# A change to a kernel

A Trainium2 kernel in Tile for eight cores. Each change is traced through the code before it is run; then its result is given, and at the end why.

## The inputs

From the reference program:

~~~python
D_MODEL = 1024
BATCH = 1
SEQ = 256
DEPTH = 2
CTX_LEN = 256
GRID_W = 64
EPS = 1e-6
CONV_W = D_MODEL // 4
CONV_K = 31
MLSTM_DH = 64
MLSTM_W = D_MODEL // 4
MLSTM_HEADS = MLSTM_W // MLSTM_DH
MLSTM_CHUNK = 64
DIFF_DH = 64
DIFF_DV = 2 * DIFF_DH
DIFF_W = D_MODEL // 2
DIFF_HEADS = DIFF_W // DIFF_DV
MIX_W = CONV_W + MLSTM_W + DIFF_W
Q_BLOCK = 128
ROPE_BASE = 10000.0
AXIS_ROT = DIFF_DH // 2
IN_SIZES = (2 * CONV_W, MLSTM_W, MLSTM_W, MLSTM_W, MLSTM_W, 4 * MLSTM_HEADS, 2 * DIFF_HEADS * DIFF_DH, 2 * DIFF_HEADS * DIFF_DH, DIFF_W)
IN_W = sum(IN_SIZES)
PEER_HEADS = 8
PEER_DK = 128
N_KEYS = 128
N_EXPERTS = N_KEYS * N_KEYS
PEER_TOPK = 16
TOKEN_BLOCK = 128
kernel_name = "hybrid_conv_mlstm_diffattn_peer_block"
_drawn_inputs = setup_float32
def setup_float32(seed: int = 0) -> dict:
    key = jax.random.key(0)
    ks = jax.random.split(key, 24)
    f32 = jnp.float32
    def nrm(k, shape, scale):
        return jax.random.normal(k, shape, f32) * scale
    gate_offset = jnp.array([0.0, 3.0, 0.0, 3.0], f32)[None, :, None]
    return {
        "x": nrm(ks[0], (BATCH, SEQ, D_MODEL), 1.0),
        "c": nrm(ks[1], (BATCH, D_MODEL), 1.0),
        "ctx": nrm(ks[2], (BATCH, CTX_LEN, D_MODEL), 1.0),
        "c_ctx": nrm(ks[3], (D_MODEL,), 1.0),
        "ada_w": nrm(ks[4], (DEPTH, D_MODEL, 6 * D_MODEL), 0.5 * D_MODEL ** -0.5),
        "ada_b": nrm(ks[5], (DEPTH, 6 * D_MODEL), 0.02),
        "norm1_g": 1.0 + nrm(ks[6], (DEPTH, D_MODEL), 0.02),
        "norm2_g": 1.0 + nrm(ks[7], (DEPTH, D_MODEL), 0.02),
        "w_in": nrm(ks[8], (DEPTH, D_MODEL, IN_W), D_MODEL ** -0.5),
        "conv_w": nrm(ks[9], (DEPTH, CONV_K, 1, CONV_W), CONV_K ** -0.5),
        "conv_b": nrm(ks[10], (DEPTH, CONV_W), 0.02),
        "conv_ln_g": 1.0 + nrm(ks[11], (DEPTH, CONV_W), 0.02),
        "conv_ln_b": nrm(ks[12], (DEPTH, CONV_W), 0.02),
        "mlstm_gate_b": gate_offset + nrm(ks[13], (DEPTH, 4, MLSTM_HEADS), 0.5),
        "mlstm_norm_g": 1.0 + nrm(ks[14], (DEPTH, MLSTM_DH), 0.02),
        "diff_lambda": nrm(ks[15], (DEPTH, 4, DIFF_DH), 0.1),
        "diff_norm_g": 1.0 + nrm(ks[16], (DEPTH, DIFF_DV), 0.02),
        "w_out": nrm(ks[17], (DEPTH, MIX_W, D_MODEL), MIX_W ** -0.5),
        "peer_wq": nrm(ks[18], (DEPTH, D_MODEL, PEER_HEADS * PEER_DK), D_MODEL ** -0.5),
        "peer_keys": nrm(ks[19], (DEPTH, PEER_HEADS, 2, N_KEYS, PEER_DK // 2), (PEER_DK // 2) ** -0.5),
        "peer_u": nrm(ks[20], (DEPTH, N_EXPERTS, D_MODEL), D_MODEL ** -0.5),
        "peer_v": nrm(ks[21], (DEPTH, N_EXPERTS, D_MODEL), PEER_HEADS ** -0.5),
        "final_g": 1.0 + nrm(ks[22], (D_MODEL,), 0.02),
    }
def setup_float32(seed=0):
    import zlib
    import numpy as np
    out = dict(_drawn_inputs(seed))
    spreads = {}
    factors = {'norm1_g': 5.138,
     'norm2_g': 4.378,
     'conv_b': 7.519,
     'conv_ln_g': 8.0,
     'conv_ln_b': 8.0,
     'mlstm_norm_g': 8.0,
     'diff_lambda': 8.0,
     'diff_norm_g': 7.298,
     'final_g': 2.828}
    for name, (base, spread) in spreads.items():
        noise = np.random.default_rng([zlib.crc32(name.encode()), seed]).standard_normal(out[name].shape)
        drawn = base * np.exp(spread * noise) if base else spread * noise
        out[name] = jnp.asarray(drawn.astype(out[name].dtype))
    for name, factor in factors.items():
        out[name] = (out[name] * factor).astype(out[name].dtype)
    return out
def setup_inputs():
    return {k: jnp.asarray(v).astype(jnp.bfloat16) for k, v in setup_float32(0).items()}
~~~

## The kernel

This version passes the check below. Parts that the changes do not touch are left out, as marked.

~~~python
import math
import numpy as np
import ml_dtypes
from concourse import mybir
import concourse.bass as bass
from concourse.kernels.custom_comms.mesh import (
    tile_mesh_allgather_device,
    tile_mesh_alltoall_device,
)
A = mybir.AluOpType
AF = mybir.ActivationFunctionType
AX = mybir.AxisListType
# ... lines 13 to 88 left out
def _kernel(tc, ins, outs):
# ... lines 90 to 94 left out
    with tc.sbuf_pool(name="cp", bufs=1) as C, tc.sbuf_pool(name="wp", bufs=1) as W, \
# ... lines 96 to 132 left out
        def mod_begin(l):
            modT[l] = C.tile([128, 48, 2], f32, name="modT%d" % l)
            begin([modT[l][:].rearrange("p (r c) v -> p r (c v)", r=8)])
        mod_begin(0)
# ... lines 137 to 148 left out
        def load_ada(l, q, gate=None):
            t = wt([128, 4, 768], bf, "ada", "GR", 2)
            ada[l, q] = t
            if gate is not None:
                gate(t[0:1, 0, 0:1])
            ld(out=t[:], in_=ins["ada_w"][l, 512 * q:512 * q + 512, :].rearrange("(k p) c -> p k c", p=128))
        load_ada(0, 0)
        ld(out=xin[0:32, :], in_=ins["ctx"][0, :, :])
        ld(out=xin[32:64, :], in_=ins["x"][0, :, :])
        load_ada(0, 1)
# ... lines 159 to 195 left out
        def load_win(l):
# ... lines 197 to 210 left out
            def rest(gate=None):
                if gate is not None:
                    gate(w[0:1, 0, 320:321])
# ... lines 214 to 237 left out
        code = pkt[:, 680:734].bitcast(i32)
        em = pkt[:, 734:798].bitcast(bf)
        mkt = pkt[:, 798:1054].bitcast(bf).rearrange("p (j t) -> p j t", j=2)
        def after(ap):
            return lambda dst: G.tensor_copy(dst, ap)
        keyr = [None, None]
        def load_keys(l):
            keyr[l] = wt([128, 8, 2, 64], bf, "keyr", "keyr")
            for p_ in range(2):
                ld(out=keyr[l][:, :, p_, :], in_=ins["peer_keys"][l, :, p_, :, :].rearrange("h n d -> n h d"))
        wo = [None, None]
        wq = {}
        def load_wo(l, gate=None):
# ... lines 251 to 256 left out
            if gate is not None:
                gate(a[0:1, 0, 0:1])
# ... lines 259 to 261 left out
        def load_wq(l, gate=None):
            for q in range(2):
                t = wt([128, 4, 1024], bf, "wq", WQ_TAG[l][q])
                if gate is not None and q == 0:
                    gate(t[0:1, 0, 0:1])
                for z in range(2):
                    r0 = 512 * q + 256 * z
                    ld(out=t[:, 2 * z:2 * z + 2, :],
                       in_=ins["peer_wq"][l, r0:r0 + 256, :].rearrange("(k p) c -> p k c", p=128))
                wq[l, q] = t
        WQ_TAG = (("X1", "X2"), ("X3", "X1"))
        H_TAG = (("X1", "X2"), ("X3", "X1"))
        V_TAG = (("X4", "X5", "X1", "X2"), ("X4", "X5", "X3", "X1"))
        Vq = {}
        def load_v(l, q, gate=None):
            t = wt([128, 16, 256], bf, "Vw", V_TAG[l][q])
            if gate is not None:
                gate(t[0:1, 0, 0:1])
            for z in range(2):
                ld(out=t[:, 8 * z:8 * z + 8, :],
                   in_=ins["peer_v"][l, 1024 * z:1024 * z + 1024, 256 * q:256 * q + 256].rearrange("(i p) d -> p i d", p=128))
            Vq[l, q] = t
# ... lines 284 to 295 left out
        def u_load4(l, tag, gate=None):
            i = uld[l]
            ublk.update(range(i, i + 4))
            st = wt([128, 4, 1024], bf, "ustx", tag)
            if gate is not None:
                gate(st[0:1, 0, 0:1])
            for z in range(2):
                r0 = 128 * i + 256 * z
                ld(out=st[:, 2 * z:2 * z + 2, :],
                   in_=ins["peer_u"][l, r0:r0 + 256, :].rearrange("(i p) d -> p i d", p=128))
            for z in range(4):
                ust[l, i + z] = st[:, z, :]
            uld[l] += 4
        def u_fill(l, n, engs="VS"):
            for _ in range(n):
                i = unext[l]
                if i >= 16:
                    return
                if UT[l] is None:
                    UT[l] = wt([128, 8, 2048], bf, "UT", "UT")
                u_load(l, i + 1)
                unext[l] += 1
                pt = pu(bf, 1024)
                for k in range(8):
                    T.transpose(pt[:, 128 * k:128 * k + 128], ust[l, i][:, 128 * k:128 * k + 128], ident[:])
                dst = UT[l][:, :, 128 * i:128 * i + 128]
                src = pt[:].rearrange("p (k j) -> p k j", k=8)
                if engs[i % len(engs)] == "V":
                    V.tensor_copy(dst, src)
                else:
                    S.activation(dst, src, AF.Copy)
                if i not in ublk:
                    u_load(l, uld[l] + 1)
# ... lines 329 to 391 left out
        def mod_mm(l):
            pm = pu()
            for ct in range(6):
                for k in range(8):
                    T.matmul(pm[:, 4 * ct:4 * ct + 4], lhsT=ada[l, k // 4][:, k % 4, 128 * ct:128 * ct + 128],
                             rhs=s4[:, :, k], start=(k == 0), stop=(k == 7))
            mod = modc[l]
            pv = pm[:, 0:24].rearrange("p (c v) -> p c v", v=4)
            V.tensor_tensor(mod[:], pv[:, :, 0:2], bc(abT[:, 6 * l:6 * l + 6].unsqueeze(2), [128, 6, 2]), A.add)
            V.tensor_tensor(mod[:], pv[:, :, 2:4], mod[:], A.add)
            gather([mod[:].rearrange("p c v -> p (c v)")])
# ... lines 403 to 410 left out
        def make_A(l, which=(0, 1)):
            for q, (nm, lst, m) in enumerate((("n1", A1, 1), ("n2", A2, 4))):
                if q not in which:
                    continue
                t = C.tile([128, 2, 8], f32, name="A_%s%d" % (nm, l))
                V.scalar_tensor_tensor(t[:], mchunk(l, m), 1.0, bc(vcol(nm, l, 8).unsqueeze(1), [128, 2, 8]),
                                       A.add, A.mult)
                lst[l] = t
# ... lines 419 to 431 left out
        mod_mm(0)
        make_wif(0)
        gate = after(modc[0][0:1, 0, 0:1])
        gate(pkt[0:1, 0:1])
# ... lines 436 to 484 left out
        def make_keys(l):
            KT[l] = wt([128, 8, 128], bf, "KT", "KT")
            kp = pu(bf, 1024)
            for h in range(8):
                T.transpose(kp[:, 128 * h:128 * h + 128], keyr[l][:, h, :, :].rearrange("p a d -> p (a d)"), ident[:])
            S.activation(KT[l][:], kp[:].rearrange("p (h n) -> p h n", h=8), AF.Copy)
# ... lines 491 to 519 left out
        make_A(0, (0,))
        mod_hl(xnv, 2, 0, A1[0], mchunk(0, 0), hs0[:, 0], hs0[:, 1])
        gather([hs0[:, a, hf].rearrange("p k u -> p (k u)") for hf in range(2) for a in range(2)])
        win_rest(after(hs0[0:1, 1, 1, 7, 31:32]))
# ... lines 524 to 526 left out
        make_A(0, (1,))
# ... lines 528 to 546 left out
        def snd_begin(s):
            if s.l not in srt:
                srt[s.l] = wt([128, 4, 8, 4, 32], f16, "sr", "GS", 2)
            s.snd, s.rcv = srt[s.l][:, 2 * s.hf], srt[s.l][:, 2 * s.hf + 1]
            begin([s.rcv.rearrange("p r a t -> p r (a t)")])
# ... lines 552 to 625 left out
        def m_scan2(s):
            c0 = s.c0
            Bn, c_, nf, nb, ze, init, keep = s.scan
            V.tensor_tensor_scan(nf, c_, ze, init(2), A.max, A.max)
            V.tensor_tensor_scan(nb[:, ::-1], c_[:, ::-1], ze, init(3), A.max, A.max)
            keep(2, nf[:, 255:256])
            keep(3, nb[:, 0:1])
            if s.q:
                nfs = fh()
                S.mul(nfs[32:64, :], nf[32:64, :], fl[32:64, 4:5])
                V.scalar_tensor_tensor(w2[32:64, c0:c0 + 256], nb[32:64, :], fl[32:64, 5:6], nfs[32:64, :], A.mult, A.add)
                s.mt = fh()
                V.scalar_tensor_tensor(s.mt[32:64, :], w2[32:64, c0:c0 + 256], -32.0, Bn[32:64, :], A.mult, A.add)
# ... lines 639 to 650 left out
        def m_soft(s):
            for i in range(2):
                mx = s.mx[i] = s.mxt[:, 4 * i:4 * i + 4]
                V.tensor_reduce(mx[:, 0:1], s.pS[i][:, 0:s.nk], AX.X, A.max)
                V.tensor_scalar(mx[:, 1:2], mx[:, 0:1], -0.125, None, A.mult)
            for i in range(2):
                s.pr[i] = fh(f16, 512)
                S.activation(s.pr[i][:, 0:s.nk], s.pS[i][:, 0:s.nk], AF.Exp, scale=0.125, bias=s.mx[i][:, 1:2],
                             accum_out=s.mx[i][:, 2:3])
# ... lines 660 to 766 left out
        def t_stat(s):
# ... lines 768 to 770 left out
            rq = s.rcv.rearrange("p (q r) a t -> p q r a t", q=2)
# ... lines 772 to 776 left out
            rv = s.rcv.rearrange("p (h s) a t -> p h s a t", s=2)
# ... lines 778 to 793 left out
        def t_mix(s):
# ... lines 795 to 836 left out
        def t_out(s):
            l, mix = s.l, s.mix
            py = ps()
            for ks in ((4, 5, 6, 7), (2, 3), (0, 1)):
                for d in range(8):
                    for k in ks:
                        T.matmul(py[:, NT * d:NT * d + NT], lhsT=wo[l][k // 4][:, k % 4, 128 * d:128 * d + 128], rhs=mix[:, k, :],
                                 start=(k == 4 and d == 0), stop=(k == 1 and d == 7))
            resid(s, py[:, 0:256].rearrange("p (k u) -> p k u", k=8), 2)
            _tap("xm%d%d" % (l, s.hf), xT[:, s.hf])
        def h2_begin(s):
            if s.l == 0:
                if 0 not in h2Tt:
                    h2Tt[0] = wt([128, 2, 8, 8, 32], f16, "h2T", "X3")[:]
                s.h2T = h2Tt[0][:, s.hf]
            else:
                s.h2T = slot9([128, 8, 8, 32], f16, "h2T", "W0")
            begin([s.h2T.rearrange("p r k u -> p r (k u)")])
        def h2_send(s):
            s.h2 = wt([128, 2, 1, 8, 32], f16, "h2", "h2", 2)
            modnorm(xT[:, s.hf:s.hf + 1], 1, s.hf, A2[s.l], mchunk(s.l, 3), s.h2[:, 0], s.h2[:, 1])
            gather([s.h2[:, 0, 0].rearrange("p k u -> p (k u)")])
        HG, NG, HK = 2, 4, 32
        def gr_begin(s):
            s.GR = wt([128, 8, 16, 32], f16, "GRt", "GR", 2)
            begin([s.GR[:].rearrange("p r i u -> p r (i u)")])
        def e_begin(s):
            t = ACT_TAG[s.l, s.hf]
            s.act = wt([128, 16, 256], f16, "act", t)[:] if t == "B2a" else slot9([128, 16, 256], f16, "act", t)
            s.uh, s.gl, s.raw = 0, 0, True
        def H(s, n, eng="S"):
            for _ in range(n):
                i = s.uh
                if i >= 16:
                    return
                s.uh += 1
                while unext[s.l] <= i:
                    u_fill(s.l, 1, "VS")
                pH = ps()
                for k in range(8):
                    T.matmul(pH[:, 0:256].rearrange("p (r u) -> p r u", r=8), lhsT=UT[s.l][:, k, 128 * i:128 * i + 128],
                             rhs=s.h2T[:, :, k, :], start=(k == 0), stop=(k == 7))
                if s.raw:
                    if eng[i % len(eng)] == "S":
                        S.activation(s.act[:, i, :], pH[:, 0:256], AF.Copy)
                    else:
                        V.tensor_copy(s.act[:, i, :], pH[:, 0:256])
                else:
                    S.activation(s.act[:, i, :], pH[:, 0:256], AF.Gelu)
        def gelu(s, n):
            while s.gl < s.uh:
                e = min(s.gl + n, s.uh)
                S.activation(s.act[:, s.gl:e, :], s.act[:, s.gl:e, :], AF.Gelu)
                s.gl = e
            s.raw = False
        def e_q(s):
            l = s.l
            pq = ps()
            pqv = pq[:].rearrange("p (h a u) -> p h a u", a=2, u=32)
            for h in range(8):
                for k in range(8):
                    T.matmul(pqv[:, h], lhsT=wq[l, k // 4][:, k % 4, 128 * h:128 * h + 128], rhs=s.h2[:, :, 0, k, :],
                             start=(k == 0), stop=(k == 7))
            q32 = fh()
            qv = q32[:].rearrange("p (h u) -> p h u", u=32)
            S.activation(qv, pqv[:, :, 1, :], AF.Copy)
            V.tensor_tensor(qv, pqv[:, :, 0, :], qv, A.add)
            s.qh = qh = fh(f16, 512)
            S.activation(qh[:, 0:256], q32[:], AF.Copy)
            V.tensor_tensor(qh[:, 256:512], q32[:], qh[:, 0:256], A.subtract)
        def e_scores(s):
            l, qh = s.l, s.qh
            b = [ps(), ps()]
            s.psc = b
            for a in range(2):
                for hh in range(HG):
                    for g in range(NG):
                        h = HG * g + hh
                        for z in range(2):
                            T.matmul(s.psc[z][NT * g:NT * g + NT, 128 * hh:128 * hh + 128],
                                     lhsT=qh[64 * z:64 * z + 64, 256 * a + NT * h:256 * a + NT * h + NT],
                                     rhs=KT[l][64 * z:64 * z + 64, h, :],
                                     start=(a == 0 and hh == 0), stop=(a == 1 and hh == HG - 1))
# ... lines 920 to 926 left out
        def e_top(s):
            psc = s.psc
            st = sm(HG * 32)
            s.stv = stv = st[:].rearrange("p (h a k) -> p h a k", a=2, k=16)
            rows2 = []
            for z in range(2):
                en = fh()
                V.scalar_tensor_tensor(en[:].bitcast(i32).rearrange("p (r n) -> p r n", n=128),
                                       psc[z][:, 0:128 * HG].bitcast(i32).rearrange("p (r n) -> p r n", n=128), -128,
                                       bc(ion[:].unsqueeze(1), [128, HG, 128]), A.bitwise_and, A.bitwise_or)
                rows2 += [(st[:, 32 * r + 16 * z:32 * r + 16 * z + 16], en[:, 128 * r:128 * r + 128]) for r in range(HG)]
            top16(rows2)
            iti = sm(HG * 32, i32)
            V.tensor_scalar(iti[:], st[:].bitcast(i32), 127, None, A.bitwise_and)
            s.itx = itx = [fh(f16, 512) for _ in range(2)]
            itv = iti[:].rearrange("p (h a k) -> p h a k", a=2, k=16)
            for a in range(2):
                S.activation(itx[a][:].rearrange("p (j h k) -> p j h k", h=HG, k=16),
                             bc(itv[:, :, a, :].rearrange("p h j -> p j h").unsqueeze(3), [128, 16, HG, 16]), AF.Copy)
        def e_cand(s):
# ... lines 947 to 983 left out
                    o = X3[:, a, :] if nn == HK else eq[:, 0:nn]
                    V.tensor_tensor(o, eq[:, 0:nn], eq[:, nn:2 * nn], A.add)
                    nn //= 2
        def e_sel(s):
            _tap("X3%d%d" % (s.l, s.hf), s.X3[:])
            pid3 = pu()
            for q in range(3):
                for g in range(NG):
                    T.matmul(pid3[HK * g:HK * g + HK, NT * q:NT * q + NT], lhsT=s.X3[:, q, :],
                             rhs=id16[:, NT * g:NT * g + NT], start=True, stop=True)
            s.K3 = M.tile([128, 3, NT], f16, name="K3", tag="K3", bufs=2)
            V.tensor_copy(s.K3[:], pid3[:, 0:3 * NT].rearrange("p (q t) -> p q t", q=3))
        def wmul(s):
            for n0 in range(0, 16, 4):
                av = s.act[:, n0:n0 + 4, :].rearrange("p i (r u) -> p i r u", u=32)
                V.tensor_tensor(av, av, s.GR[:, :, n0:n0 + 4, :].rearrange("p r i u -> p i r u"), A.mult)
        def g_chunk(s, c4):
            if c4 == 0:
                s.GS = wt([128, 128, 32], f16, "GSt", "GS", 2)
            tb = 8 * c4
            Ae = fr(f16, 1024)
            Be = fr(f16, 1024)
            Av = Ae[:].rearrange("p (i t) -> p i t", t=8)
            Bv = Be[:].rearrange("p (i t) -> p i t", t=8)
            def kc(q):
                return bc(s.K3[:, q, tb:tb + 8].unsqueeze(1), [128, 128, 8])
            V.tensor_tensor(Av, kc(0), ix[:], A.is_equal)
            V.tensor_tensor(Bv, kc(1), ix[:], A.is_equal)
            V.tensor_tensor(Av, Av, kc(2), A.mult)
            s.AB = Av, Bv
        def g_mm(s, c4):
            Av, Bv = s.AB
            for b2 in range(2):
                pg = ps()
                for t in range(4):
                    T.matmul(pg[:, 128 * t:128 * t + 128], lhsT=Bv[:, :, 4 * b2 + t], rhs=Av[:, :, 4 * b2 + t],
                             start=True, stop=True)
                tt = 8 * c4 + 4 * b2
                S.activation(s.GS[:, :, tt:tt + 4].rearrange("p i t -> p t i"),
                             pg[:].rearrange("p (t i) -> p t i", t=4), AF.Copy)
        def g_send(s):
            a2a(s.GS[:].rearrange("p (s i) u -> p s (i u)", s=8))
        def pr_begin(q0, q1):
            PR = wt([128, 8, 2 * (q1 - q0), 32], f16, "PR", "GR", 2)
            begin([PR[:].rearrange("p r d t -> p r (d t)")])
            return PR
        def out_piece(s, qs, fill=()):
            nd = 2 * len(qs)
            q0 = min(qs)
            PO = wt([128, 8, nd, 32], f16, "PO", "GS", 2)
            for q in qs:
                for d in range(2):
                    pd = ps()
                    for i in range(16):
                        T.matmul(pd[:, 0:256], lhsT=Vq[s.l, q][:, i, 128 * d:128 * d + 128],
                                 rhs=s.act[:, i, :], start=(i == 0), stop=(i == 15))
                    dst = PO[:, :, 2 * (q - q0) + d, :]
                    src = pd[:, 0:256].rearrange("p (s u) -> p s u", u=32)
                    if d % 2 == 0:
                        V.tensor_copy(dst, src)
                    else:
                        S.activation(dst, src, AF.Copy)
            a2a(PO[:].rearrange("p s d t -> p s (d t)"))
        def in_piece(s, PR, q0, q1):
            nd = 2 * (q1 - q0)
            pdl = ps()
            for r in range(8):
                T.matmul(pdl[:, 0:32 * nd], lhsT=id16[:], rhs=PR[:, r].rearrange("p d t -> p (d t)"),
                         start=(r == 0), stop=(r == 7))
            resid(s, pdl[:, 0:32 * nd].rearrange("p (k u) -> p k u", u=32), 5, 2 * q0, 2 * q1)
        def next_begin(hf):
            t = wt([128, 8, 2, 8, 32], f16, "hT", H_TAG[1][0] if hf == 0 else "X1")
            hTt[1, hf] = t
            begin([t[:, :, a].rearrange("p r k u -> p r (k u)") for a in range(2)])
        def next_h(hf):
            hs = wt([128, 2, 1, 8, 32], f16, "hs1", "h2", 2)
            modnorm(xT[:, hf:hf + 1], 1, hf, A1[1], mchunk(1, 0), hs[:, 0], hs[:, 1])
            gather([hs[:, a, 0].rearrange("p k u -> p (k u)") for a in range(2)])
        c, x = half(0, 0), half(0, 1)
        snd_begin(c)
# ... lines 1064 to 1069 stand in the diff
        p_qk(c)
        p_m(c)
        g_qk(c)
        m_scan(c)
        m_copy(c)
        m_scan2(c)
        m_scores(c)
        m_conv_in(c)
        p_if(x)
        m_soft(c)
        m_val(c)
        g_if(x)
        m_softn(c)
        p_qk(x)
        m_emt(c)
        m_weight(c, 0)
        m_trans(c)
        m_conv(c)
        m_out(c)
# ... lines 1089 to 1179 stand in the diff
        PRc = pr_begin(0, 4)
        u_load(1, 3)
        make_wif(1)
        out_piece(c, (2, 3, 0, 1))
        wmul(x)
        PRx = pr_begin(2, 4)
        out_piece(x, (2, 3))
        in_piece(c, PRc, 0, 4)
        next_begin(0)
        next_h(0)
        PRy = pr_begin(0, 2)
        ublk.clear()
        u_fill(1, 2, "VS")
        out_piece(x, (0, 1))
        c1 = half(1, 0)
        hv_begin(c1)
        p_if(c1)
        p_qk(c1)
        p_m(c1)
        in_piece(x, PRx, 2, 4)
        next_begin(1)
        g_if(c1)
        g_qk(c1)
        m_copy(c1)
        in_piece(x, PRy, 0, 2)
        next_h(1)
        _tap("xe0", xT[:])
        m_scan(c1)
        m_scan2(c1)
        m_val(c1)
        u_fill(1, 2, "VS")
        x1 = half(1, 1)
        gate = after(x1.hT[0:1, 7, 1, 7, 31:32])
        load_wo(1, gate)
        u_load4(1, "X4")
        u_load4(1, "X5")
        hv_begin(x1)
        snd_begin(x1)
        x = x1
        p_if(x)
        g_if(x)
        p_qk(x)
        g_qk(x)
        p_m(x)
        m_copy(x)
        m_rope(x)
        m_scan(x)
        m_scan2(x)
        m_val(x)
        m_scores(x)
        m_conv_in(x)
        m_soft(x)
        load_wq(1)
        u_fill(1, 3, "VS")
        m_emt(x)
        m_weight(x, 0)
        m_softn(x)
        m_weight(x, 2)
        m_trans(x)
        m_conv(x)
        m_out(x)
        m_out2(x)
        h2_begin(x)
        make_keys(1)
        u_fill(1, 3, "VS")
        t_stat(x)
        u_fill(1, 2, "VS")
        t_mix(x)
        t_out(x)
        h2_send(x)
        gr_begin(x)
        u_fill(1, 3, "VS")
        e_q(x)
        e_begin(x)
        gate = after(x.h2T[0:1, 7, 7, 31:32])
        load_v(1, 2, gate)
        load_v(1, 3)
        e_scores(x)
        H(x, 1)
        e_top(x)
        H(x, 3)
        e_cand(x)
        H(x, 2)
        e_sel(x)
        gelu(x, 16)
        for c4 in range(4):
            g_chunk(x, c4)
            H(x, 2)
            g_mm(x, c4)
        g_send(x)
        H(x, 16)
        load_v(1, 0)
        load_v(1, 1)
        S.preload_act_table_set("natural_log_exp_and_others")
        PR0 = pr_begin(2, 4)
        wmul(x)
# ... lines 1276 to 1298 left out
~~~

## The check

Each version is built for the chip and then run in the instruction-level simulator with its race detector on. The run must end, and the outputs must be finite and agree with the reference within bounds. A version can fail by a data race, a semaphore race, a deadlock, NaN or inf, wrong values, a read of memory that it has not written, or a refusal by the build. The simulator fills memory that was never written with NaN and refuses most reads of bytes that still belong to an earlier tile. Tile gives a tile its slot at its first write; tiles of one tag take their slots in the order in which the code first writes them, while other ready work may be reordered; a deadlock over slots is found when the kernel is built.

## Change 1, to the kernel above

~~~diff
--- before.py
+++ after.py
@@ -1064,6 +1064,8 @@
         hv_begin(c)
         gate = after(c.hT[0:1, 7, 1, 7, 31:32])
         load_wo(0, gate)
+        load_ada(1, 0)
+        load_ada(1, 1)
         hv_begin(x)
         p_if(c)
         g_if(c)
@@ -1089,91 +1091,85 @@
         p_m(x)
         g_qk(x)
         m_out2(c)
+        gate = after(c.rcv[0:1, 7, 3, 31:32])
+        load_wq(0, gate)
+        load_keys(0)
+        u_load4(0, "X4")
+        mod_begin(1)
         m_rope(x)
         m_scan(x)
-        m_scan2(x)
         make_small()
         m_copy(x)
         m_val(x)
         m_scores(x)
+        t_stat(c)
+        m_scan2(x)
+        mod_mm(1)
+        make_A(1)
+        h2_begin(c)
+        t_mix(c)
         m_conv_in(x)
+        t_out(c)
+        m_soft(x)
         m_emt(x)
+        make_keys(0)
         m_weight(x, 0)
-        m_soft(x)
-        u_fill(0, 1, "VS")
+        h2_send(c)
         snd_begin(x)
-        gate = after(c.rcv[0:1, 7, 3, 31:32])
-        load_wq(0, gate)
-        load_keys(0)
         m_weight(x, 2)
         m_softn(x)
-        t_stat(c)
         m_trans(x)
+        e_q(c)
         m_conv(x)
         m_out(x)
-        u_fill(0, 1, "VS")
+        e_scores(c)
         m_out2(x)
-        t_mix(c)
         gate = after(x.rcv[0:1, 7, 3, 31:32])
-        u_load4(0, "X4", gate)
-        u_load4(0, "X5")
-        h2_begin(c)
-        t_out(c)
-        make_keys(0)
-        h2_send(c)
-        t_stat(x)
-        gate = after(c.h2T[0:1, 7, 7, 31:32])
-        load_ada(1, 0, gate)
-        load_ada(1, 1)
-        load_v(0, 2)
-        load_v(0, 3)
+        u_load4(0, "X5", gate)
         h2_begin(x)
-        e_q(c)
-        t_mix(x)
+        u_fill(0, 2, "VS")
         e_begin(c)
         e_begin(x)
-        H(c, 2)
-        e_scores(c)
+        e_top(c)
+        H(c, 4)
+        t_stat(x)
+        H(c, 1)
+        e_cand(c)
+        t_mix(x)
+        H(c, 4)
         t_out(x)
         H(c, 2)
         h2_send(x)
-        e_top(c)
-        H(c, 4)
-        mod_begin(1)
-        H(c, 2)
+        e_sel(c)
+        gr_begin(c)
+        gate = after(x.h2T[0:1, 7, 7, 31:32])
+        load_v(0, 2, gate)
+        load_v(0, 3)
         e_q(x)
-        e_scores(x)
-        mod_mm(1)
-        make_A(1)
-        gate = after(x.h2T[0:1, 7, 7, 31:32])
-        load_v(0, 0, gate)
+        for c4 in range(4):
+            g_chunk(c, c4)
+            H(c, 1)
+            g_mm(c, c4)
+            if c4 == 1:
+                e_scores(x)
+        g_send(c)
+        gr_begin(x)
+        load_v(0, 0)
         load_v(0, 1)
         load_win(1)()
         load_keys(1)
-        gr_begin(c)
-        H(c, 4)
-        e_cand(c)
-        H(c, 2)
-        e_sel(c)
-        x.raw = True
-        for c4 in range(4):
-            g_chunk(c, c4)
-            H(x, 1)
-            g_mm(c, c4)
         e_top(x)
         e_cand(x)
-        g_send(c)
-        H(x, 3)
+        x.raw = True
+        H(x, 5)
         gelu(c, 8)
-        gelu(x, 16)
-        gr_begin(x)
-        H(x, 4)
+        wmul(c)
+        gelu(x, 8)
         e_sel(x)
         for c4 in range(4):
             g_chunk(x, c4)
             H(x, 2)
             g_mm(x, c4)
-        wmul(c)
         g_send(x)
         H(x, 16)
         S.preload_act_table_set("natural_log_exp_and_others")
~~~

### Trace

1. The diff, in order.
- Hunk 1: `load_ada(1, 0)` and `load_ada(1, 1)` move to just after `load_wo(0, gate)`. They use tag "GR", 2 slots.
- Hunk 2, top: `load_wq(0, gate)` (X1, X2), `load_keys(0)`, `u_load4(0, "X4")` (now ungated) and `mod_begin(1)` move up behind `m_out2(c)`.
- Hunk 2, mixer of x: `m_scan2(x)` and `m_soft(x)` change place. `t_stat(c)`, `t_mix(c)`, `t_out(c)`, `h2_begin(c)`, `h2_send(c)`, `mod_mm(1)`, `make_A(1)`, `make_keys(0)`, `e_q(c)` and `e_scores(c)` are interleaved with it.
- Two `u_fill(0, 1, "VS")` calls become one `u_fill(0, 2, "VS")`.
- Hunk 2, experts: `e_top(c)`, `e_cand(c)` and `e_sel(c)` move up. The `H(c, n)` calls are redistributed. The chunk loop holds `H(c, 1)` in place of `H(x, 1)`, and holds `e_scores(x)` at c4 == 1.
- Hunk 2, end: `H(x, 5)`, `gelu(c, 8)`, `wmul(c)` and `gelu(x, 8)` come before `e_sel(x)`. The later `wmul(c)` is gone.

2. Tag "GR". First writes run in the order ada(0,0), ada(0,1), ada(1,0), ada(1,1), GRt of c, GRt of x. Tile ada(1,0) needs ada(0,0) released; its reader is `mod_mm(0)`, which stands far above. GRt of c needs ada(1,0) released; its reader `mod_mm(1)` stands above `gr_begin(c)`. Each release precedes the next demand in the code, so this closes.

3. Exchange pairing: could a `begin` be met by the wrong send? The new order is `mod_begin(1)` / `mod_mm(1)` (its `gather`), `h2_begin(c)` / `h2_send(c)`, `snd_begin(x)` / `m_out2(x)`, `h2_begin(x)` / `h2_send(x)`, `gr_begin(c)` / `g_send(c)`, `gr_begin(x)` / `g_send(x)`. `m_out2` is left out, and is taken as the send of x because the `x.rcv` gate follows it. No `begin` is issued while another waits for its send, so the order of announcements matches the order of sends. The semaphores inside `begin` and `gather` are not printed.

4. Names moved earlier. `make_A(1)` reads `mchunk(1, m)`, which follows `mod_begin(1)` and `mod_mm(1)`. `h2_send(c)` reads `A2[0]`, made by `make_A(0, (1,))` at the top, and `xT` after `t_out(c)`. `e_scores(c)` reads `KT[0]`, created by `make_keys(0)`, which follows `load_keys(0)`. `e_q(c)` reads `wq[0, q]`, set by `load_wq(0, gate)`. `m_soft(x)` follows `m_scores(x)`. Whether `m_scores` reads anything that `m_scan2` sets is in left-out lines.

5. Tag "GS", from srt[0] on: srt[0], then GSt of c, then GSt of x. The third of these first writes needs srt[0] released. Its printed reads in `t_stat(x)` come before `g_chunk(x, 0)`. This closes.

6. Tags X1 and X2: `load_v(0, 2, gate)` stands before `e_q(x)`, yet takes the slot of `wq[0, 0]`, which `e_q(x)` still reads. Is that a cycle? The tile waits for the release of wq, which waits for `e_q(x)`. `e_q(x)` reads only `wq` and `s.h2`, written by `h2_send(x)` above, and runs on `T`, `S` and `V` while the gate's copy is on `G`, so it can run ahead of the waiting gate. No printed line makes `e_q(x)` depend on V. Not a cycle.

7. X4 and X5: `load_v(0, 0)` takes X4 once the four `ust` blocks there are transposed. These are consumed by `u_fill` inside `H`, which needs only UT and PSUM from `pu`. All the `H(c, ...)` calls stand above `load_v(0, 0)`, so the order is sound. The start of `uld[0]` lies in left-out lines, but dropping two early fills only shifts which blocks land in X4 and X5.

8. Expert loop of c: does `H` still cover all 16 blocks? `e_begin(c)` sets `s.uh = 0`. Each trip of `H` takes `i = s.uh`, adds one and writes `s.act[:, i, :]`.
- Old counts for c: 2 + 2 + 4 + 2 + 4 + 2 = 16.
- New counts: `H(c, 4)` covers i = 0..3; `H(c, 1)` covers i = 4; `H(c, 4)` covers i = 5..8; the kept `H(c, 2)` after `t_out(x)` covers i = 9, 10; the loop's `H(c, 1)` covers i = 11 at c4 = 0, i = 12 at c4 = 1, i = 13 at c4 = 2, and i = 14 at c4 = 3. That is 4 + 1 + 4 + 2 + 4 = 15.

9. Could a sixteenth trip stand elsewhere? The second hunk covers old lines 1089 to 1179 whole, and the printed text resumes at `PRc = pr_begin(0, 4)`. After the loop the only `H` calls in this hunk are `H(x, 5)`, the loop's `H(x, 2)` and `H(x, 16)`, all on x. `H` is the printed writer of `act` from the matmul; `gelu` and `wmul` work in place. `u_fill` writes only UT, so filling block 15 for x does not help c.

10. What follows for c.
- `gelu(c, 8)` loops while `s.gl < s.uh` with uh = 15: it covers 0..7, then 8..14. Block 15 is untouched.
- `wmul(c)` runs n0 = 0, 4, 8, 12. At n0 = 12, `av = s.act[:, 12:16, :]`, so the `V.tensor_tensor(av, av, ...)` reads `act[:, 15, :]`. That is 256 fp16 values, 512 bytes per partition, in each of 128 partitions.
- `out_piece(c, (2, 3, 0, 1))` would then use `rhs=s.act[:, i, :]` for i = 15.

The act tile of c is fresh from `e_begin(c)`, and no printed line has written its block 15. The bytes are either never written, so NaN, or still belong to an earlier user of that slot, so the read is refused. `slot9` and ACT_TAG are not printed, so which of the two cannot be said.

11. Half x: `H(x, 5)` gives 0..4, `gelu(x, 8)` covers those five and clears `raw`, the loop adds 8 (5..12) and `H(x, 16)` finishes 13..15 with Gelu fused. That is 16. The dropped `H` belongs only to c.

12. PSUM for `e_scores(x)` at c4 == 1: its two `ps()` tiles stay live until `e_top(x)`, while c4 = 2 and 3 take one `ps()` for `H` and two for `g_mm` each. The old code likewise held the two tiles of c across `H` and `t_out`. Only the pool size would decide more, and it is not shown. The Trainium skill's PSUM page makes bank × quadrant the unit that must be kept apart between engines, and nothing printed here puts two live tiles in one bank.

13. Weighing. The waits, tags and exchange order hold as far as printed. The count of `H(c)` is 15 on every schedule, and `wmul(c)` is the first reader of the missing sixteenth block. The forecast is that the run will stop on a read of memory that was not written, or that still holds an older tile, at `wmul(c)`. NaN or wrong output values are the lesser alternatives, should that read be let through.

Verdict before the run: it reads memory that it has not written, or goes out of bounds (chance of passing: 3 in 100).

### Result

The version read memory that it had not written, or went out of bounds.

~~~text
concourse.bass_interp.WorkerFailure: Worker process crashed during simulation: 2 (exit code 1), 3 (exit code 1), 4 (exit code 1), 5 (exit code 1), 6 (exit code 1), 7 (exit code 1)
Worker 2 raised RuntimeError: Attempt to read data for sbuf tensor act_1197 (id: 158) accessed memory that's potentially conflicting with
- win_160 (line 113, id: 23)
(The other workers' errors are in this exception's `raised`, and on stderr.)
~~~

## Trying a fix

Steps 8 to 10 hold. The message's `act_1197` is the `act` tile of half c (likely, since the name carries no half), whose block 15 no `H(c, n)` writes; the bytes that `wmul(c)` reads there still belong to `win_160`, the slot's earlier tile. One sixteenth trip has to stand before `gelu(c, 8)`.

~~~diff
--- before.py
+++ after.py
@@ -1153,4 +1153,5 @@
             if c4 == 1:
                 e_scores(x)
+        H(c, 1)
         g_send(c)
         gr_begin(x)
~~~

The counts for c become 4 + 1 + 4 + 2 + 4 + 1 = 16, so `gelu(c, 8)` covers 0..7 and 8..15, and `wmul(c)` and `out_piece` read written blocks. The new trip takes one more `ps()` tile while the two of `e_scores(x)` are live, as trips c4 = 2 and 3 already do, and fills block 15 of `UT` before `load_v(0, 0)`. Half x keeps its 16. The main risk is a second fault hidden in the reordered mixer or in left-out lines. Chance of passing: 83 in 100.

The patched version passed the check.

The run confirms that sixteen trips of `H` on c suffice; the patched version was not run on a chip. The patch cures the fault and gives up no part of the change. "has to stand before `gelu(c, 8)`" is too strict: after it `s.raw` is False, so a trip between it and `wmul(c)` would apply `AF.Gelu` itself. That `wmul(c)` is the refused reader is likely; the message names no instruction.

## Why change 1 failed

The rule is the check's own: most reads of bytes that still belong to an earlier tile are refused. Before the change the `H(c, n)` calls added up to the whole tile ahead of `wmul(c)`, the likely refused reader, since it is the first printed reader of the last block. By the code a chip would be harmed too (not run): that block would hold stale data, scaled by `s.GR` and summed into the output by `out_piece`.

The trace in hindsight. The forecast was right. Step 8 decided it with the count of fifteen, step 9 excluded another writer, and step 10 found the likely reader.

Step 10 left open whether the bytes were unwritten or another tile's; the message settles it as another tile's. Steps 3, 4, 7 and 12 rested partly on left-out lines. The reason given in step 7 also missed that, with fifteen trips on c, block 15 of `UT` may be filled only in `H(x, 16)`, below `load_v(0, 0)`; the added trip puts that fill above it. The patched version keeps the moved loads, the tag orders and `e_scores(x)` inside the loop, so those doubts cause no failure in the simulator; it settles nothing about the chip.

To carry over. When calls that each advance a block counter are redistributed over a schedule, add up the counts for each half before the first reader of the whole tile; a final call ahead of that reader that runs to the bound, as `H(x, 16)` does for x, closes any shortfall.
